# Filler matmuls on TensorE between the dependent steps of the doubling levels and the RWKV chunk-state chain, to keep the PE clock up

A Trainium2 kernel in raw Bass, reviewed for correctness before it was run.

## The reference

~~~python
import jax, jax.numpy as jnp
from jax import lax
import numpy as np
D_MODEL = 1024
BATCH = 1
SEQ = 256
DEPTH = 1
PLE_DIM = 256
HEAD_DIM = 64
FOX_HEADS = 8
RWKV_HEADS = 8
FOX_WIDTH = FOX_HEADS * HEAD_DIM
RWKV_WIDTH = RWKV_HEADS * HEAD_DIM
MIX_WIDTH = FOX_WIDTH + RWKV_WIDTH
Q_BLOCK = 128
DECAY_LORA = 64
ICLR_LORA = 64
GATE_LORA = 128
FOX_IN = 4 * FOX_WIDTH + FOX_HEADS
RWKV_IN = 3 * RWKV_WIDTH + DECAY_LORA + ICLR_LORA + GATE_LORA
IN_WIDTH = FOX_IN + RWKV_IN
FOX_SPLIT_IDX = (FOX_WIDTH, 2 * FOX_WIDTH, 3 * FOX_WIDTH, 4 * FOX_WIDTH)
RWKV_SPLIT_IDX = (RWKV_WIDTH, 2 * RWKV_WIDTH, 3 * RWKV_WIDTH,
                  3 * RWKV_WIDTH + DECAY_LORA, 3 * RWKV_WIDTH + DECAY_LORA + ICLR_LORA)
N_EXPERTS = 32
TOP_K = 4
EXPERT_FF = 1024
SWIGLU_LIMIT = 7.0
SWIGLU_ALPHA = 1.702
MOE_BLOCK = 256
NORM_EPS = 1e-6
GN_EPS = 64e-5
kernel_name = "fox_rwkv7_hybrid_moe_ple_block"
def rmsnorm(x, g):
    xf = x.astype(jnp.float32)
    y = xf * lax.rsqrt(jnp.mean(xf * xf, axis=-1, keepdims=True) + NORM_EPS)
    return (y * g.astype(jnp.float32)).astype(x.dtype)
def token_shift(z):
    return jnp.pad(z[:, :-1], ((0, 0), (1, 0), (0, 0)))
def fox_attention(q, k, v, log_f):
    B, S, H, Dh = q.shape
    nblk = S // Q_BLOCK
    c = jnp.cumsum(log_f, axis=1)
    c_keys = c.transpose(0, 2, 1)
    qb = q.reshape(B, nblk, Q_BLOCK, H, Dh).transpose(1, 0, 2, 3, 4)
    cb = c.reshape(B, nblk, Q_BLOCK, H).transpose(1, 0, 3, 2)
    kpos = jnp.arange(S)
    scale = HEAD_DIM ** -0.5
    def block(args):
        i, q_i, c_i = args
        s = jnp.einsum('bqhd,bkhd->bhqk', q_i, k, preferred_element_type=jnp.float32) * scale
        s = s + (c_i[..., :, None] - c_keys[..., None, :])
        qpos = i * Q_BLOCK + jnp.arange(Q_BLOCK)
        s = jnp.where(kpos[None, :] <= qpos[:, None], s, -jnp.inf)
        pr = jax.nn.softmax(s, axis=-1)
        return jnp.einsum('bhqk,bkhd->bqhd', pr.astype(v.dtype), v)
    out = lax.map(block, (jnp.arange(nblk), qb, cb))
    return out.transpose(1, 0, 2, 3, 4).reshape(B, S, H, Dh)
def rwkv7_recurrence(r, w, k, v, a, b):
    B, S, H, N = r.shape
    def step(state, inp):
        r_t, w_t, k_t, v_t, a_t, b_t = inp
        sa = jnp.einsum('bhvk,bhk->bhv', state, a_t)
        state = (state * w_t[:, :, None, :] + sa[..., None] * b_t[:, :, None, :]
                 + v_t[..., None] * k_t[:, :, None, :])
        return state, jnp.einsum('bhvk,bhk->bhv', state, r_t)
    xs = tuple(t.transpose(1, 0, 2, 3) for t in (r, w, k, v, a, b))
    _, y = lax.scan(step, jnp.zeros((B, H, N, N), jnp.float32), xs)
    return y.transpose(1, 0, 2, 3)
def rwkv7_time_mix(z_all, mu, w0, w2, a0, a2, g2, k_k, k_a, r_k, ln_w, ln_b):
    B, S, _ = z_all.shape
    f32 = jnp.float32
    z = (z_all + (token_shift(z_all) - z_all) * mu).astype(f32)
    r, k, v, zw, za, zg = jnp.split(z, RWKV_SPLIT_IDX, axis=-1)
    w_log = -jax.nn.softplus(-(w0.astype(f32) + jnp.tanh(zw) @ w2.astype(f32))) - 0.5
    decay = jnp.exp(-jnp.exp(w_log))
    a = jax.nn.sigmoid(a0.astype(f32) + za @ a2.astype(f32))
    g = jax.nn.sigmoid(zg) @ g2.astype(f32)
    heads = lambda t: t.reshape(B, S, RWKV_HEADS, HEAD_DIM)
    kk = heads(k * k_k.astype(f32))
    kk = kk / jnp.maximum(jnp.sqrt(jnp.sum(kk * kk, axis=-1, keepdims=True)), 1e-12)
    k = k * (1.0 + (a - 1.0) * k_a.astype(f32))
    rh, kh, vh, ah = heads(r), heads(k), heads(v), heads(a)
    y = rwkv7_recurrence(rh, heads(decay), kh, vh, -kk, kk * ah)
    mean = jnp.mean(y, axis=-1, keepdims=True)
    var = jnp.mean(jnp.square(y - mean), axis=-1, keepdims=True)
    y = ((y - mean) * lax.rsqrt(var + GN_EPS)).reshape(B, S, RWKV_WIDTH)
    y = y * ln_w.astype(f32) + ln_b.astype(f32)
    bonus = jnp.sum(rh * kh * r_k.astype(f32), axis=-1, keepdims=True) * vh
    y = (y + bonus.reshape(B, S, RWKV_WIDTH)) * g
    return y.astype(z_all.dtype)
def moe_ffn(h, w_router, b_router, w_gu, b_gu, w_down, b_down):
    B, S, D = h.shape
    xt = h.reshape(-1, D)
    N = xt.shape[0]
    NK = N * TOP_K
    logits = (xt @ w_router).astype(jnp.float32) + b_router.astype(jnp.float32)
    top_val, top_idx = lax.top_k(logits, TOP_K)
    gates = jax.nn.softmax(top_val, axis=-1)
    flat_e = top_idx.reshape(-1)
    flat_tok = jnp.arange(NK) // TOP_K
    order = jnp.argsort(flat_e)
    e_sorted, tok_sorted, g_sorted = flat_e[order], flat_tok[order], gates.reshape(-1)[order]
    counts = jnp.bincount(flat_e, length=N_EXPERTS)
    group_start = jnp.cumsum(counts) - counts
    padded = ((counts + MOE_BLOCK - 1) // MOE_BLOCK) * MOE_BLOCK
    pad_end = jnp.cumsum(padded)
    pad_start = pad_end - padded
    dest = pad_start[e_sorted] + (jnp.arange(NK) - group_start[e_sorted])
    n_blocks = -(-NK // MOE_BLOCK) + N_EXPERTS
    P = n_blocks * MOE_BLOCK
    pad_tok = jnp.full((P,), N, jnp.int32).at[dest].set(tok_sorted.astype(jnp.int32))
    pad_gate = jnp.zeros((P,), jnp.float32).at[dest].set(g_sorted)
    block_e = jnp.clip(jnp.searchsorted(pad_end, jnp.arange(n_blocks) * MOE_BLOCK, side='right'),
                       0, N_EXPERTS - 1)
    def expert_block(args):
        idx, gt, e = args
        xb = jnp.take(xt, idx, axis=0, mode='fill', fill_value=0)
        hh = (xb @ w_gu[e] + b_gu[e]).astype(jnp.float32)
        glu = jnp.minimum(hh[:, :EXPERT_FF], SWIGLU_LIMIT)
        lin = jnp.clip(hh[:, EXPERT_FF:], -SWIGLU_LIMIT, SWIGLU_LIMIT)
        act = (glu * jax.nn.sigmoid(SWIGLU_ALPHA * glu) * (lin + 1.0)).astype(xt.dtype)
        return (act @ w_down[e] + b_down[e]).astype(jnp.float32) * gt[:, None]
    y_pad = lax.map(expert_block, (pad_tok.reshape(n_blocks, MOE_BLOCK),
                                   pad_gate.reshape(n_blocks, MOE_BLOCK), block_e))
    out = jnp.zeros((N, D), jnp.float32).at[pad_tok].add(y_pad.reshape(P, D), mode='drop')
    return out.astype(h.dtype).reshape(B, S, D)
def setup_inputs(seed: int = 0) -> dict:
    key = jax.random.key(seed)
    ks = iter(jax.random.split(key, 40))
    L = DEPTH
    f32 = jnp.float32
    def nrm(shape, scale):
        return jax.random.normal(next(ks), shape, f32) * scale
    def gain(shape):
        return 1.0 + nrm(shape, 0.05)
    def unif(shape, lo, hi):
        return jax.random.uniform(next(ks), shape, f32, minval=lo, maxval=hi)
    return {
        "x": nrm((BATCH, SEQ, D_MODEL), 1.0),
        "p": nrm((DEPTH, BATCH, SEQ, PLE_DIM), 1.0),
        "mix_norm": gain((L, D_MODEL)),
        "w_in": nrm((L, D_MODEL, IN_WIDTH), D_MODEL ** -0.5),
        "fox_f_bias": unif((L, FOX_HEADS), 1.0, 5.0),
        "fox_q_norm": gain((L, HEAD_DIM)),
        "fox_k_norm": gain((L, HEAD_DIM)),
        "rwkv_mu": unif((L, RWKV_IN), 0.0, 1.0),
        "rwkv_w0": unif((L, RWKV_WIDTH), -6.5, -1.5),
        "rwkv_w2": nrm((L, DECAY_LORA, RWKV_WIDTH), 0.1),
        "rwkv_a0": nrm((L, RWKV_WIDTH), 0.1),
        "rwkv_a2": nrm((L, ICLR_LORA, RWKV_WIDTH), 0.1),
        "rwkv_g2": nrm((L, GATE_LORA, RWKV_WIDTH), GATE_LORA ** -0.5),
        "rwkv_k_k": 0.85 + nrm((L, RWKV_WIDTH), 0.02),
        "rwkv_k_a": 1.0 + nrm((L, RWKV_WIDTH), 0.02),
        "rwkv_r_k": nrm((L, RWKV_HEADS, HEAD_DIM), 0.1),
        "rwkv_ln_w": gain((L, RWKV_WIDTH)),
        "rwkv_ln_b": nrm((L, RWKV_WIDTH), 0.01),
        "w_out": nrm((L, MIX_WIDTH, D_MODEL), MIX_WIDTH ** -0.5),
        "moe_norm": gain((L, D_MODEL)),
        "w_router": nrm((L, D_MODEL, N_EXPERTS), D_MODEL ** -0.5),
        "b_router": nrm((L, N_EXPERTS), 0.01),
        "w_gu": nrm((L, N_EXPERTS, D_MODEL, 2 * EXPERT_FF), D_MODEL ** -0.5),
        "b_gu": nrm((L, N_EXPERTS, 2 * EXPERT_FF), 0.01),
        "w_down": nrm((L, N_EXPERTS, EXPERT_FF, D_MODEL), EXPERT_FF ** -0.5),
        "b_down": nrm((L, N_EXPERTS, D_MODEL), 0.01),
        "ple_norm": gain((L, D_MODEL)),
        "w_ple_gate": nrm((L, D_MODEL, D_MODEL), D_MODEL ** -0.5),
        "w_ple_proj": nrm((L, PLE_DIM, D_MODEL), PLE_DIM ** -0.5),
        "final_norm": gain((D_MODEL,)),
    }
def reference(x, p, mix_norm, w_in, fox_f_bias, fox_q_norm, fox_k_norm, rwkv_mu, rwkv_w0, rwkv_w2,
              rwkv_a0, rwkv_a2, rwkv_g2, rwkv_k_k, rwkv_k_a, rwkv_r_k, rwkv_ln_w, rwkv_ln_b, w_out,
              moe_norm, w_router, b_router, w_gu, b_gu, w_down, b_down, ple_norm, w_ple_gate,
              w_ple_proj, final_norm):
    B, S, _ = x.shape
    for i in range(DEPTH):
        h = rmsnorm(x, mix_norm[i])
        z = h @ w_in[i]
        z_fox, z_rwkv = z[..., :FOX_IN], z[..., FOX_IN:]
        fq, fk, fv, fog, ff = jnp.split(z_fox, FOX_SPLIT_IDX, axis=-1)
        hd = lambda t: t.reshape(B, S, FOX_HEADS, HEAD_DIM)
        q = rmsnorm(hd(fq), fox_q_norm[i])
        k = rmsnorm(hd(fk), fox_k_norm[i])
        log_f = jax.nn.log_sigmoid(ff.astype(jnp.float32) + fox_f_bias[i].astype(jnp.float32))
        fox_out = fox_attention(q, k, hd(fv), log_f).reshape(B, S, FOX_WIDTH) * jax.nn.sigmoid(fog)
        rwkv_out = rwkv7_time_mix(z_rwkv, rwkv_mu[i], rwkv_w0[i], rwkv_w2[i], rwkv_a0[i], rwkv_a2[i],
                                  rwkv_g2[i], rwkv_k_k[i], rwkv_k_a[i], rwkv_r_k[i],
                                  rwkv_ln_w[i], rwkv_ln_b[i])
        x = x + jnp.concatenate([fox_out, rwkv_out], axis=-1) @ w_out[i]
        x = x + moe_ffn(rmsnorm(x, moe_norm[i]), w_router[i], b_router[i], w_gu[i], b_gu[i],
                        w_down[i], b_down[i])
        gate = jax.nn.sigmoid(rmsnorm(x, ple_norm[i]) @ w_ple_gate[i])
        x = x + gate * (p[i] @ w_ple_proj[i])
    return rmsnorm(x, final_norm)
_drawn_inputs = setup_inputs
def setup_inputs(seed=0):
    import zlib
    import numpy as np
    out = dict(_drawn_inputs(seed))
    spreads = {}
    factors = {'fox_q_norm': 3.666,
     'fox_k_norm': 3.784,
     'rwkv_k_k': 2.892,
     'rwkv_ln_b': 4.426,
     'b_gu': 8.0,
     'b_down': 8.0,
     'ple_norm': 6.95}
    for name, (base, spread) in spreads.items():
        noise = np.random.default_rng([zlib.crc32(name.encode()), seed]).standard_normal(out[name].shape)
        drawn = base * np.exp(spread * noise) if base else spread * noise
        out[name] = __import__('jax').numpy.asarray(drawn.astype(out[name].dtype))
    for name, factor in factors.items():
        out[name] = (out[name] * factor).astype(out[name].dtype)
    return out
~~~

## The kernel before

This version passed the check below.

Parts that the change does not touch are left out, as marked.

~~~python
from contextlib import ExitStack
import concourse.bass as bass
from concourse import mybir
F32 = mybir.dt.float32
F16 = mybir.dt.float16
I32 = mybir.dt.int32
ALU = mybir.AluOpType
ACT = mybir.ActivationFunctionType
AX = mybir.AxisListType
P = 128
D = 1024
SEQ = 256
TB = SEQ // P
KD = D // P
PLE = 256
HD = 64
NHEAD = 8
NJ = NHEAD * HD // P
CH = 64
NC = SEQ // CH
NE = 32
TOPK = 4
FF = 1024
KF = FF // P
LIMIT = 7.0
SALPHA = 1.702
EPS = 1e-6
GN_EPS = 64e-5
DECAY = 0.6065306597126334
SLOTS = 64
NCH = SEQ // SLOTS
NITEM = NE + SEQ * TOPK // SLOTS
IW = NITEM + 1
NSLOT = 6
NRAW = 3
WSCALE = 64.0
MARKS = 3
PW = 512
FAR = 1000.0
FOXW, RW0 = NHEAD * HD, 4 * NHEAD * HD + NHEAD
ZP = [(RW0 + 3 * FOXW, 256), (RW0 + FOXW, PW), (RW0, PW), (RW0 + 2 * FOXW, PW),
      (0, PW), (FOXW, PW), (3 * FOXW, PW), (2 * FOXW, PW)]
NPRE = len(ZP) + 2
Z_PIECE = [0] * 2 + [1] * 4 + [2] * 4 + [3] * 4 + [4] * 4 + [5] * 4 + [6] * 4
NZ = len(Z_PIECE)
N_SHIFT = 14
Z_DONE = [2, 6, 10, 14, 18, 22, 26, NZ + 3]
def layout(spec):
    at, out = 0, {}
    for name, n in spec:
        out[name] = (at, at + n)
        at += n
    return out, at
CONST, NCONST = layout([("ident", P), ("blk", P), ("inclT", CH), ("strictT", CH), ("m0", CH)]
                       + [(f"m{k}T", CH) for k in range(6)]
                       + [("eye", CH), ("causal", 3 * P), ("reset", SEQ), ("tri", P), ("ones", SEQ),
                          ("iota_s", 2 * SLOTS), ("delta", NHEAD), ("iota_i", IW), ("thr", 1), ("eval", 1),
                          ("far", P)])
PARAM, NPARAM = layout([("mix", KD), ("ple", KD), ("mu", N_SHIFT), ("w0", NJ), ("a0", NJ), ("k_k", NJ),
                        ("k_a", NJ), ("r_k", NJ), ("ln_w", NJ), ("ln_b", NJ), ("qn", 1), ("kn", 1), ("fb", 1)])
LEVELS = range(1, 6)
_heads = iter([("sc", 0), ("sc", 1)]
              + [x for h in range(NHEAD) for x in [("pt", h), ("o", h)] + [("sc", h + 2)] * (h + 2 < NHEAD)])
def take(n):
    return [x for _, x in zip(range(n), _heads)]
MIX_ORDER = [("vp", 0), ("z", 18), ("bp", 0), ("z", 19), ("kp", 0), ("z", 20), ("ma", 0), ("z", 21), ("mk", 0),
             ("z", 22), ("aa", 0), ("z", 23), ("q", 1), ("z", 24), ("t", 1), ("tt", 1), ("q", 2), ("z", 25),
             ("z", 26), ("t", 2), ("tt", 2), ("q", 3), ("z", 27), ("t", 3), ("tt", 3), ("z", 28), ("q", 4),
             ("qss", 0), ("t", 4), ("kss", 0), ("tt", 4), ("q", 5)]
MIX_ORDER += take(1) + [("tt", 5)] + take(1)
for _c in range(NC):
    MIX_ORDER += [("x", _c)] + take(1) + [("u", _c)] + take(1) + [("d", _c)] + take(1 + _c % 2) + [("y", _c)] + take(2)
MIX_ORDER += take(99)
PE_STEPS = ([f"hT{k}" for k in range(KD)] + ["z0", "z1"] + [f"z{n}" for n in range(2, 6)] + ["uwua"]
            + [f"z{n}" for n in range(6, 10)] + ["g", "ssk"] + [f"z{n}" for n in range(10, 18)] + ["bn"])
PE_STEPS += [f"{kind}{n}" for kind, n in MIX_ORDER]
PE_STEPS += ["mean", "var", "xo0", "xo1", "xo2", "xo3"] + [f"h2T{k}" for k in range(KD)]
PE_STEPS += ["logits", "rank", "rrT", "grT", "count", "pos", "ri", "gi", "ei"]
ON_VECTOR = {"ma": ["at"], "mk": ["mk"], "aa": ["aa", "mq1"], "z": [], "vp": [], "bp": [], "kp": [],
             "qss": ["qn", "ksqf"], "kss": ["kn", "ck0", "ck1"], "x": [], "y": []}
ON_SCALAR = {"vp": ["vp"], "bp": ["bp"], "kp": ["kp"], "qss": ["qrs"], "kss": ["krs"]}
mixv, mixa = [], []
for kind, n in MIX_ORDER:
    mixv += ON_VECTOR.get(kind, [])
    mixa += ON_SCALAR.get(kind, [])
    if kind == "z":
        mixa += [f"z{n}"]
        mixv += ["ffabs"] * (n == NZ) + ["fc", "qsq"] * (n == NZ + 2)
        mixa += ["ffe", "ffl"] * (n == NZ)
    elif kind == "q":
        mixv += [f"mq{n + 1}"] * (n < 5)
        mixa += [f"q{n}"]
    elif kind in ("t", "tt"):
        mixv += [f"{kind}{n}"]
    elif kind == "sc":
        mixv += [f"mx{n}"] + [f"ck{n + 2}"] * (n + 2 < NHEAD)
        mixa += [f"p{n}"]
    elif kind == "pt":
        mixv += [f"pr{n}"]
        mixa += [f"pt{n}"]
    elif kind == "o":
        mixv += [f"o{n}"] * (n % 2)
    elif kind == "u":
        mixv += [f"u{n}"]
    elif kind == "d":
        mixv += [f"s{n}"]
    elif kind in ("x", "y"):
        mixa += [f"{kind}{n}"]
DVE_STEPS = (["init", "rstd0", "hn0", "rstd1", "hn1"] + [f"hT{k}" for k in range(0, KD, 2)]
             + [f"sh{n}" for n in range(6)] + ["ksq", "scan"] + [f"sh{n}" for n in range(6, 10)] + ["kmax", "kk", "bprod"]
             + [f"sh{n}" for n in range(10, 14)] + ["tildes"]
             + mixv + ["cent", "vsq", "mix"] + [f"xo{g}" for g in range(4)]
             + ["rs2", "h2"] + [f"h2T{k}" for k in range(0, KD, 2)]
             + ["lg", "sel", "gr", "rr", "rrT", "valid", "oh", "tabs"])
ACT_STEPS = (["ssq0", "sd0", "ssq1", "sd1"] + [f"hT{k}" for k in range(1, KD, 2)]
             + [f"z{n}" for n in range(6)] + ["lz", "swaa"] + [f"z{n}" for n in range(6, 10)] + ["nk", "exps", "g"]
             + [f"z{n}" for n in range(10, 18)] + mixa
             + ["gsd", "ssq2", "sd2"] + [f"h2T{k}" for k in range(1, KD, 2)] + ["hh", "lex", "grT"])
def fox_rwkv7_moe_ple(nc, t, out):
    with ExitStack() as ctx:
        def sb(name, shape, dt=F32):
            return ctx.enter_context(nc.sbuf_tensor(name, shape, dt))
        def sem(name):
            return ctx.enter_context(nc.semaphore(name))
        PS = ctx.enter_context(nc.psum_tensor("PS", [P, 8, 512], F32))
        PSF = PS[:, :, :].rearrange("p b n -> p (b n)")
# ... lines 127 to 131 left out
        B = sb("B", [P, 15, D])
        FG = sb("FG", [P, NJ, SEQ])
        FV = sb("FV", [P, TB, FOXW])
        rz = sb("rz", [P, 4, SEQ + 4])
        LZ = sb("LZ", [P, 2, SEQ])
# ... lines 137 to 140 left out
        S = sb("S", [P, 2, NJ * HD])
        XU = sb("XU", [P, 2, NJ * HD])
        WC = sb("WC", [P, NJ * NC])
        col = sb("col", [P, 32])
        epsc = sb("epsc", [P, 4])
        EI = sb("EI", [1, 64], I32)
        RI = sb("RI", [P, IW, TB])
        GI = sb("GI", [P, IW, TB])
        bcur = sb("bcur", [P, 16])
        bT = FG[:, :, :].rearrange("p a b -> p (a b)")[:, 0:NE * 16].rearrange("p (e n) -> p e n", n=16)
        def c_(name):
            return con[:, CONST[name][0]:CONST[name][1]]
        def p_(name, i=0):
# ... lines 154 to 166 left out
        QT = xq[:, 0:D].rearrange("p (j t) -> p j t", j=NJ)
        KT = xq[:, D:2 * D].rearrange("p (j t) -> p j t", j=NJ)
        hn = B[:, 0:2, :]
        AR = B[:, 10:12, :].rearrange("p a n -> p (a n)").rearrange("p (g s c) -> p g s c", g=16, s=2)
# ... lines 171 to 185 left out
        fv2 = FV[:, :, :].rearrange("p a b -> p (a b)")
        def half(ap):
            return ap.bitcast(F16)
        HH = half(B[:, 12, :]).rearrange("p (b d) -> p b d", b=TB)
        HL = half(B[:, 13, :]).rearrange("p (b d) -> p b d", b=TB)
        xh, xl, ah, al = (half(fv2[:, a:a + 256]) for a in (0, 256, 512, 768))
        PM = half(rzf[:, 0:TB * SLOTS // 2]).rearrange("p (b t) -> p b t", b=TB)
        PG = rzf[:, 128:128 + 2 * TB * SLOTS].rearrange("p (b t) -> p b t", b=TB)
# ... lines 194 to 198 left out
        R = fv2[:, 0:24 * NE].rearrange("p (s e) -> p s e", e=NE)
        RRT, GRT = lora[:, 0:SEQ], lora[:, SEQ:2 * SEQ]
        SEL4 = lora[:, 2 * SEQ:3 * SEQ].rearrange("p (b n) -> p b n", b=TB)
        OH = lora[:, 768:768 + IW]
        TOP = lora[:, 832:848].rearrange("p (b n) -> p b n", b=TB)
        GTEQ = LZ[:, 0, 0:192]
# ... lines 205 to 240 left out
        TPE_STEPS = ["pp", "t0", "t1"] + [f"gate{g}" for g in range(4)]
        TDVE_STEPS = ["x30", "x31", "hT0", "hT1", "rstd"]
        TACT_STEPS = ["hT0", "ssq0", "hT1", "ssq1", "sd"]
# ... lines 244 to 257 left out
        def _(sp):
# ... lines 259 to 271 left out
            for n, slot, before in ((6, 0, 1), (7, 1, 5), (8, 4, 17), (9, 5, 21)):
                sp.wait_ge(s_pe, pe_at[f"z{before}"])
                src = t[f"wz{n}"] if n < len(ZP) else t["wo"][n - len(ZP)]
                sp.dma_start(ring[:, slot, :], src).then_inc(s_slot[slot], 16)
            for q, before in ((0, 25), (1, NZ + 2), (2, 9)):
                sp.wait_ge(s_pe, pe_at[f"z{before}"])
                sp.dma_start(ring[:, q, :], t["we"][0, q]).then_inc(s_slot[q], 16)
            sp.wait_ge(s_pe, pe_at[f"sc{NHEAD - 1}"])
            sp.dma_start(xq[:, :], t["x"]).then_inc(s_x2, 16)
            sp.wait_ge(s_dve, dve_at[f"o{NHEAD - 1}"])
# ... lines 282 to 314 left out
        def _(pe):
            def fin(mm, name):
                finish(mm, "pe", name)
            ident = c_("ident")
            blk = c_("blk")
            pe.wait_ge(s_in, 32)
            for b in range(TB):
                pe.wait_ge(s_dve, dve_at[f"hn{b}"])
                for k in range(KD):
                    mm = pe.transpose(PS[:, k, b * P:(b + 1) * P], hn[:, b, k * P:(k + 1) * P], ident)
                    if b == TB - 1:
                        fin(mm, f"hT{k}")
            pe.wait_ge(s_act, act_at[f"hT{KD - 1}"])
            pe.wait_ge(s_dve, dve_at[f"hT{KD - 2}"])
            def z(n):
                if n >= 4:
                    pe.wait_ge(s_act, act_at[f"z{n - 4}"])
                piece = Z_PIECE[n] if n < NZ else 7
                first = n >= NZ or n == 0 or Z_PIECE[n - 1] != piece
                if first and n != NZ:
                    pe.wait_ge(s_slot[piece % NSLOT], 16 * (piece // NSLOT + 1))
                if n == NZ:
                    pe.wait_ge(s_aux, 64)
                width = ZP[piece][1]
                w = ring[:, piece % NSLOT, 0:KD * width].rearrange("p (k c) -> p k c", k=KD)
                at = (n - Z_PIECE.index(piece)) * P if n < NZ else 0
                for k in range(KD):
                    flags = dict(start=(k == 0), stop=(k == KD - 1))
                    if n < NZ:
                        mm = pe.matmul(bank(n % 4, SEQ), w[:, k, at:at + P], hT[:, k, :], **flags)
                    elif n == NZ:
                        mm = pe.matmul(PS[0:NHEAD, n % 4, 0:SEQ], wff[:, k, :], hT[:, k, :], **flags)
                    else:
                        b = n - NZ - 1
                        mm = pe.matmul(bank(n % 4), hT[:, k, b * P:(b + 1) * P], w[:, k, :], **flags)
                fin(mm, f"z{n}")
            def sums(b0, src, name):
                for j in range(NJ):
                    mm = pe.matmul(PS[:, b0 + j // 2, (j % 2) * SEQ:(j % 2 + 1) * SEQ], blk, src[:, j, :],
                                   start=True, stop=True)
                fin(mm, name)
            for n in range(6):
# ... lines 357 to 359 left out
            for j in range(NJ):
                cols = slice((j % 2) * SEQ, (j % 2 + 1) * SEQ)
                pe.matmul(PS[:, 4 + j // 2, cols], lora[0:64, j * P:(j + 1) * P], LZ[0:64, 0, :], start=True, stop=True)
                mm = pe.matmul(PS[:, 6 + j // 2, cols], lora[64:P, j * P:(j + 1) * P], LZ[64:P, 0, :],
                               start=True, stop=True)
            fin(mm, "uwua")
            for n in range(6, 10):
                z(n)
            pe.wait_ge(s_act, act_at["swaa"])
            for j in range(NJ):
                mm = pe.matmul(PS[:, 4 + j // 2, (j % 2) * SEQ:(j % 2 + 1) * SEQ],
                               lora[:, FOXW + j * P:FOXW + (j + 1) * P], LZ[:, 1, :], start=True, stop=True)
            fin(mm, "g")
            pe.wait_ge(s_dve, dve_at["ksq"])
            sums(6, b4(7), "ssk")
            for n in range(10, 18):
                z(n)
            pe.wait_ge(s_dve, dve_at["bprod"])
            pe.wait_ge(s_act, act_at["nk"])
            sums(6, b4(7), "bn")
            def per_head(b0, lhs, rhs, n=CH):
                for g in range(16):
                    for h2 in range(2):
                        rows = slice(64 * h2, 64 * h2 + 64)
                        f = PSF[rows, b0 * 512 + g * n:b0 * 512 + (g + 1) * n]
                        mm = pe.matmul(f, lhs(rows, g), rhs(rows, g), start=True, stop=True)
                return mm
            def eye(rows, g):
                return con[rows, CONST["ident"][0] + rows.start:CONST["ident"][0] + rows.stop]
            def blocks(i):
                return lambda rows, g: b16(i)[rows, g, :]
            pe.wait_ge(s_dve, dve_at["tildes"])
            pe.wait_ge(s_act, act_at["g"])
            def ar(rows, g):
                return AR[rows, g, :, :].rearrange("p s c -> p (s c)")
            def matrices(kind):
                if kind == "vp":
                    fin(per_head(4, blocks(2), eye), "vp0")
                elif kind == "bp":
                    fin(per_head(6, blocks(4), eye), "bp0")
                elif kind == "kp":
                    pe.wait_ge(s_act, act_at["vp"])
                    fin(per_head(4, blocks(1), eye), "kp0")
                elif kind == "ma":
                    pe.wait_ge(s_act, act_at["kp"])
                    fin(per_head(4, blocks(4), ar, 2 * CH), "ma0")
                elif kind == "mk":
                    pe.wait_ge(s_dve, dve_at["at"])
                    fin(per_head(4, blocks(1), ar, 2 * CH), "mk0")
                elif kind == "aa":
                    pe.wait_ge(s_dve, dve_at["mk"])
                    fin(per_head(4, lambda rows, g: AR[rows, g, 0, :], blocks(4)), "aa0")
                elif kind == "qss":
                    pe.wait_ge(s_dve, dve_at["qsq"])
                    pe.wait_ge(s_act, act_at[f"z{NZ + 2}"])
                    sums(0, rzf.rearrange("p (j t) -> p j t", j=NJ), "qss0")
                elif kind == "kss":
                    pe.wait_ge(s_dve, dve_at["ksqf"])
                    sums(2, rzf.rearrange("p (j t) -> p j t", j=NJ), "kss0")
            def level(kind, k):
                if kind == "q":
                    pe.wait_ge(s_dve, dve_at[f"tt{k - 1}" if k > 1 else "mq1"])
                    fin(per_head(4, blocks(1), blocks(8)), f"q{k}")
                elif kind == "t":
                    pe.wait_ge(s_act, act_at[f"q{k}"])
                    fin(per_head(6, blocks(14), blocks(4)), f"t{k}")
                else:
                    pe.wait_ge(s_act, act_at[f"q{k}"])
                    fin(per_head(4, blocks(4), blocks(14)), f"tt{k}")
            def head(kind, h):
                j, rows = h // 2, slice(64 * (h % 2), 64 * (h % 2) + 64)
                dec = slice(rows.start, rows.start + 40)
                if kind == "sc":
                    pe.wait_ge(s_dve, dve_at[f"ck{h}"])
                    for b in range(TB):
                        o = PS[:, h % 2, b * P:(2 * b + 1) * P]
                        n = (b + 1) * P
                        pe.matmul(o, QT[rows, j, b * P:(b + 1) * P], KT[rows, j, 0:n], start=True, stop=False)
                        mm = pe.matmul(o, CQ[dec, b * P:(b + 1) * P], CKh[dec, 0:n], start=False, stop=True)
                elif kind == "pt":
                    pe.wait_ge(s_dve, dve_at[f"pr{h}"])
                    for i in range(3):
                        mm = pe.transpose(PS[:, 2, i * P:(i + 1) * P], att[:, h % 2, i * P:(i + 1) * P], ident)
                else:
                    pe.wait_ge(s_act, act_at[f"pt{h}"])
                    if h % 2 == 0 and h >= 2:
                        pe.wait_ge(s_dve, dve_at[f"o{h - 1}"])
                    v = slice(h * HD, (h + 1) * HD)
                    pe.matmul(PS[rows, 3, 0:P], FV[:, 0, v], lzf[:, 0:P], start=True, stop=True)
                    pe.matmul(PS[rows, 3, P:2 * P], FV[:, 0, v], lzf[:, P:2 * P], start=True, stop=False)
                    mm = pe.matmul(PS[rows, 3, P:2 * P], FV[:, 1, v], lzf[:, 2 * P:3 * P], start=False, stop=True)
                fin(mm, f"{kind}{h}")
            def state(kind, c):
                def both(b0, pairs):
                    for j in range(NJ):
                        g = j * NC + c
                        for h2 in range(2):
                            rows = slice(64 * h2, 64 * h2 + 64)
                            for i, (lhs, rhs) in enumerate(pairs):
                                mm = pe.matmul(PS[rows, b0, j * 64:(j + 1) * 64], lhs(rows, g, j), rhs(rows, g, j),
                                               start=(i == 0), stop=(i == len(pairs) - 1))
                    return mm
                def blk_(i):
                    return lambda rows, g, j: b16(i)[rows, g, :]
                def of(x, s):
                    return lambda rows, g, j: x[rows, s, j * 64:(j + 1) * 64]
                def ar_(s):
                    return lambda rows, g, j: AR[rows, g, s, :]
                if kind == "x":
                    if c == 0:
                        pe.wait_ge(s_dve, dve_at["tt5"])
                    else:
                        pe.wait_ge(s_dve, dve_at[f"s{c - 1}"])
                    mm = both(4, [(ar_(0), of(S, c % 2)), (blk_(2), blk_(3))])
                elif kind == "u":
                    pe.wait_ge(s_act, act_at[f"x{c}"])
                    mm = both(5, [(blk_(14), of(XU, 0))])
                elif kind == "d":
                    pe.wait_ge(s_dve, dve_at[f"u{c}"])
                    mm = both(7, [(blk_(6), of(XU, 1)), (blk_(7), blk_(3))])
                else:
                    if c:
                        pe.wait_ge(s_act, act_at[f"y{c - 1}"])
                    mm = both(6, [(of(S, c % 2), ar_(1)), (of(XU, 1), blk_(12)), (blk_(3), blk_(13))])
                fin(mm, f"{kind}{c}")
            for kind, n in MIX_ORDER:
                if kind == "z":
                    z(n)
                elif kind in ("q", "t", "tt"):
                    level(kind, n)
                elif kind in ("sc", "pt", "o"):
                    head(kind, n)
                elif kind in ("x", "u", "d", "y"):
                    state(kind, n)
                else:
                    matrices(kind)
            def w_out(g, first):
                q, b = g // 2, g % 2
                w = ring[:, 4 + q, :].rearrange("p (k c) -> p k c", k=KD)
                for k in range(NJ) if first else range(NJ, KD):
                    mm = pe.matmul(bank(g), mixT[:, k, b * P:(b + 1) * P], w[:, k, :],
                                   start=(k == 0), stop=(k == KD - 1))
                return mm
            pe.wait_ge(s_act, act_at[f"y{NC - 1}"])
            sums(4, b4(8), "mean")
            pe.wait_ge(s_dve, dve_at[f"o{NHEAD - 1}"])
            pe.wait_ge(s_slot[4], 32)
            w_out(0, True)
            pe.wait_ge(s_dve, dve_at["vsq"])
            sums(6, b4(1), "var")
            w_out(1, True)
            pe.wait_ge(s_slot[5], 32)
            w_out(2, True)
            w_out(3, True)
            pe.wait_ge(s_dve, dve_at["mix"])
            for g in range(4):
                fin(w_out(g, False), f"xo{g}")
            pe.wait_ge(s_dve, dve_at["h2"])
            for k in range(KD):
                if k >= 4:
                    if k % 2:
                        pe.wait_ge(s_act, act_at[f"h2T{k - 4}"])
                    else:
                        pe.wait_ge(s_dve, dve_at[f"h2T{k - 4}"])
                for b in range(TB):
                    mm = pe.transpose(PS[:, 4 + k % 4, b * P:(b + 1) * P], H2[:, b, k * P:(k + 1) * P], ident)
                fin(mm, f"h2T{k}")
            pe.wait_ge(s_act, act_at[f"h2T{KD - 1}"])
            pe.wait_ge(s_dve, dve_at[f"h2T{KD - 2}"])
            for b in range(TB):
                for k in range(KD):
                    mm = pe.matmul(PS[:, 0, b * NE:(b + 1) * NE], h2T[:, k, b * P:(b + 1) * P], wr[:, k, :],
                                   start=(k == 0), stop=(k == KD - 1))
            fin(mm, "logits")
            pe.wait_ge(s_dve, dve_at["sel"])
            pe.matmul(PS[:, 1, 0:NE], c_("tri"), R[:, 2, :], start=True, stop=True)
            pe.matmul(PS[:, 1, NE:2 * NE], c_("tri"), R[:, 3, :], start=True, stop=False)
            fin(pe.matmul(PS[:, 1, NE:2 * NE], c_("ones")[:, 0:P], R[:, 2, :], start=False, stop=True), "rank")
            def rows4(i):
                return R[:, i:i + 4, :].rearrange("p a b -> p (a b)")
            pe.wait_ge(s_dve, dve_at["rr"])
            for b in range(TB):
                mm = pe.transpose(PS[:, 2, b * P:(b + 1) * P], rows4(4 + 4 * b), ident)
            fin(mm, "rrT")
            for b in range(TB):
                mm = pe.transpose(PS[:, 3, b * P:(b + 1) * P], rows4(12 + 4 * b), ident)
            fin(mm, "grT")
            for b in range(TB):
                mm = pe.matmul(PS[:, 4, 0:1], SEL4[:, b, :], c_("ones")[:, 0:1], start=(b == 0), stop=(b == 1))
            fin(mm, "count")
            pe.wait_ge(s_dve, dve_at["valid"])
            fin(pe.matmul(PS[:, 5, 0:1], c_("tri"), col[:, 20:21], start=True, stop=True), "pos")
            pe.wait_ge(s_dve, dve_at["oh"])
            pe.wait_ge(s_act, act_at["grT"])
            for b in range(TB):
                mm = pe.matmul(PS[:, 6, b * 64:b * 64 + IW], RRT[:, b * P:(b + 1) * P], OH, start=True, stop=True)
            fin(mm, "ri")
            for b in range(TB):
                mm = pe.matmul(PS[:, 7, b * 64:b * 64 + IW], GRT[:, b * P:(b + 1) * P], OH, start=True, stop=True)
            fin(mm, "gi")
            pe.matmul(PS[0:1, 1, 0:IW], c_("eval"), OH, start=True, stop=True)
            fin(pe.matmul(PS[0:1, 1, NITEM + 1:NITEM + 2], col[:, 20:21], c_("ones")[:, 0:1], start=True, stop=True), "ei")
            pe.wait_ge(s_dve, dve_at["tabs"])
            pe.wait_ge(s_bd, 16)
            for b in range(TB):
                for q in range(2):
                    mm = pe.matmul(bank(2 * q + b), GRT[0:NE, b * P:(b + 1) * P], bdn[:, q * 512:(q + 1) * 512],
                                   start=True, stop=True)
            for n in range(MARKS):
                mm = pe.matmul(bank(4), zpad[:, 0:P], zpad, start=True, stop=True)
                mm.then_inc(s_used, 1)
            def gather(n):
# ... lines 572 to 578 left out
            def scatter():
                for b in range(TB):
                    for q in range(2):
                        rows = slice(64 * q, 64 * q + 64)
                        mm = pe.matmul(bank(2 * q + b), GTs[rows, b * P:(b + 1) * P], ysb[rows, :],
                                       start=False, stop=False, skip_group_check=True)
                mm.then_inc(s_scat, 1)
            def parts(q):
                w = half(ring[:, NRAW + q % NRAW, :]).rearrange("p (s k c) -> p s k c", s=2, k=KD)
                return w[:, 0], w[:, 1]
            gather(1)
            last_item = pe.value_load(EI[0:1, NITEM + 1:NITEM + 2], min_val=NE - 1, max_val=NITEM - 1)
            def item(i, last=False):
                pe.wait_ge(s_xl, i + 1)
                for q in range(4):
                    wh, wl = parts(q)
                    pe.wait_ge(s_lo, 6 * i + (q + 1))
                    for f in range(4):
# ... lines 597 to 599 left out
                        for k in range(KD):
                            slots = slice(k * SLOTS, (k + 1) * SLOTS)
                            pe.matmul(o, wh[:, k, cols], xh[:, slots], start=(k == 0), stop=False)
                            pe.matmul(o, wh[:, k, cols], xl[:, slots], start=False, stop=False)
                            mm = pe.matmul(o, wl[:, k, cols], xh[:, slots], start=False, stop=(k == KD - 1))
                    mm.then_inc(s_used, 1)
                pe.wait_ge(s_glu, i + 1)
# ... lines 607 to 611 left out
                for b in range(TB):
                    mm = pe.transpose(PS[:, 5, b * P:(b + 1) * P], PG[:, b, :], ident)
                mm.then_inc(s_gtp, 1)
                pe.wait_ge(s_eact, i + 1)
                for q in range(4, 6):
# ... lines 617 to 619 left out
                    for k in range(KF):
                        slots = slice(k * SLOTS, (k + 1) * SLOTS)
                        pe.matmul(o, ah[:, slots], wh[:, k, :], start=(k == 0), stop=False)
                        pe.matmul(o, ah[:, slots], wl[:, k, :], start=False, stop=False)
                        mm = pe.matmul(o, al[:, slots], wh[:, k, :], start=False, stop=(k == KF - 1))
                    mm.then_inc(s_used, 1)
            with pe.Fori(0, last_item) as i:
                item(i)
            item(last_item, last=True)
            pe.wait_ge(s_ysb, last_item + 2)
            pe.wait_ge(s_gt, last_item + 2)
# ... lines 631 to 638 left out
            for b in range(TB):
                pe.wait_ge(s_tdve, tdve_at[f"x3{b}"])
                for k in range(KD):
                    mm = pe.transpose(PS[:, b + 2 * (k // 4), k % 4 * P:(k % 4 + 1) * P],
                                      xs[:, b, k * P:(k + 1) * P], ident)
                finish(mm, "tpe", f"t{b}")
            for b in range(TB):
# ... lines 646 to 654 left out
        def _(act):
# ... lines 656 to 676 left out
            def z(n):
# ... lines 678 to 688 left out
                elif n == NZ:
                    fin(act.activation(tmp8[:, 0, :], PS[0:NHEAD, n % 4, 0:SEQ], ACT.Identity,
                                       bias=p_("fb")[0:NHEAD, :]), f"z{n}")
                else:
                    fin(act.activation(FV[:, n - NZ - 1, :], bank(n % 4), ACT.Copy), f"z{n}")
            for n in range(6):
# ... lines 695 to 720 left out
            for kind, n in MIX_ORDER:
# ... lines 722 to 738 left out
                elif kind == "q":
                    pe_done(f"q{n}")
                    fin(act.activation(B[:, 4, :], two(4), ACT.Copy), f"q{n}")
                elif kind == "sc":
                    act.wait_ge(s_dve, dve_at[f"mx{n}"])
                    a, m, u = att[:, n % 2, :], 22 + 2 * (n % 2), 26 + 2 * (n % 2)
                    act.activation(a[:, 0:P], a[:, 0:P], ACT.Exp, bias=col[:, m:m + 1], accum_out=col[:, u:u + 1])
                    fin(act.activation(a[:, P:3 * P], a[:, P:3 * P], ACT.Exp, bias=col[:, m + 1:m + 2],
                                       accum_out=col[:, u + 1:u + 2]), f"p{n}")
                elif kind == "pt":
                    pe_done(f"pt{n}")
                    if n:
                        pe_done(f"o{n - 1}")
                    fin(act.activation(lzf, PS[:, 2, 0:3 * P], ACT.Copy), f"pt{n}")
                elif kind == "x":
                    pe_done(f"x{n}")
# ... lines 755 to 761 left out
            def high(i, q):
                act.wait_ge(s_slot[q % NRAW], 32 * i + (16 * ((2, 2, 1)[q % NRAW] + q // NRAW + 1)))
                if not isinstance(i, int):
                    act.wait_ge(s_used, 6 * i + (q + MARKS - 2))
                act.activation(half(ring[:, NRAW + q % NRAW, 0:2048]), ring[:, q % NRAW, :], ACT.Copy,
                               scale=WSCALE).then_inc(s_hi, 1)
            high(0, 0)
# ... lines 769 to 795 left out
            last_item = act.value_load(EI[0:1, NITEM + 1:NITEM + 2], min_val=NE - 1, max_val=NITEM - 1)
            def item(i, last=False):
                output(6 * i + (MARKS))
                high(i, 3)
# ... lines 800 to 808 left out
            with act.Fori(0, last_item) as i:
                item(i)
            item(last_item, last=True)
            output(6 * last_item + (6 + MARKS))
            def fin_t(ins, name):
# ... lines 814 to 841 left out
        def _(v):
# ... lines 843 to 856 left out
            def bc(name, g=16):
                return c_(name).unsqueeze(1).to_broadcast([P, g, CH])
            v.memset(epsc[:, 0:1], EPS)
            v.memset(epsc[:, 1:2], GN_EPS)
# ... lines 861 to 872 left out
            def shift(n):
                dst = LZ[:, n, :] if n < 2 else b4((1, 0, 2)[(n - 2) // 4])[:, (n - 2) % 4, :]
                act_done(f"z{n}")
                link(tt(dst, rz[:, n % 4, 0:SEQ], rz[:, n % 4, 1:SEQ + 1], ALU.subtract))
# ... lines 877 to 885 left out
            for j in range(NJ):
                ins = v.tensor_tensor_scan(b4(8)[:, j, :], c_("reset"), b4(3)[:, j, :], 0.0, ALU.mult, ALU.add)
            link(ins)
            fin(tt(B[:, 3, :], B[:, 8, :], B[:, 3, :], ALU.subtract), "scan")
# ... lines 890 to 925 left out
            def decay_rows(h):
                if h >= 2:
                    pe_done(f"sc{h - 2}")
                a = CONST["delta"][0] + h
                dec = slice(64 * (h % 2), 64 * (h % 2) + 40)
                fin(v.tensor_scalar(CKh[dec, :], CK[dec, :], con[dec, a:a + 1], None, ALU.mult), f"ck{h}")
            for kind, n in MIX_ORDER:
                if kind == "z" and n == NZ:
                    link(v.memset(lora[:, 0:2 * SEQ], 0.0))
                    for a in (0, 64):
# ... lines 936 to 940 left out
                    fin(v.tensor_scalar(tmp8[:, 2, :], tmp8[:, 0, :], 0.0, None, ALU.min), "ffabs")
                elif kind == "z" and n == NZ + 2:
                    act_done("ffl")
                    link(tt(tmp8[:, 0, :], tmp8[:, 2, :], tmp8[:, 1, :], ALU.subtract))
                    link(v.tensor_tensor_scan(CQ[0:8, :], c_("ones")[0:8, :], tmp8[:, 0, :], 0.0, ALU.mult, ALU.add))
                    v.tensor_copy(CQ[64:72, :], CQ[0:8, :])
                    v.tensor_scalar(CK[96:104, :], CQ[0:8, :], -1.0, None, ALU.mult)
# ... lines 948 to 966 left out
                elif kind == "aa":
# ... lines 968 to 972 left out
                    mask_level(1)
                elif kind == "q" and n < 5:
                    mask_level(n + 1)
                elif kind == "t":
                    pe_done(f"t{n}")
                    fin(tt(B[:, 8, :], two(6), B[:, 8, :], ALU.add), f"t{n}")
                elif kind == "tt":
                    pe_done(f"tt{n}")
                    fin(tt(B[:, 14, :], two(4), B[:, 14, :], ALU.add), f"tt{n}")
                elif kind == "sc":
                    pe_done(f"sc{n}")
                    if n >= 2:
                        pe_done(f"pt{n - 2}")
                    a, m = att[:, n % 2, :], 22 + 2 * (n % 2)
                    link(tt(a, PS[:, n % 2, 0:3 * P], c_("causal"), ALU.add))
                    v.tensor_reduce(col[:, m:m + 1], a[:, 0:P], AX.X, ALU.max)
                    link(v.tensor_reduce(col[:, m + 1:m + 2], a[:, P:3 * P], AX.X, ALU.max))
                    fin(v.tensor_scalar(col[:, m:m + 2], col[:, m:m + 2], -1.0, None, ALU.mult), f"mx{n}")
                    if n + 2 < NHEAD:
                        decay_rows(n + 2)
                elif kind == "pt":
                    act_done(f"p{n}")
                    a, u = att[:, n % 2, :], 26 + 2 * (n % 2)
                    link(v.reciprocal(col[:, u:u + 2], col[:, u:u + 2]))
                    v.tensor_scalar(a[:, 0:P], a[:, 0:P], col[:, u:u + 1], None, ALU.mult)
                    fin(v.tensor_scalar(a[:, P:3 * P], a[:, P:3 * P], col[:, u + 1:u + 2], None, ALU.mult), f"pr{n}")
                elif kind == "o" and n % 2:
                    pe_done(f"o{n}")
                    j = n // 2
# ... lines 1002 to 1025 left out
            def low(i, q):
                hi, lo = (half(ring[:, NRAW + q % NRAW, a:a + 2048]) for a in (0, 2048))
                v.wait_ge(s_hi, 6 * i + (q + 1))
                v.scalar_tensor_tensor(out=lo, in0=ring[:, q % NRAW, :], scalar=WSCALE, in1=hi,
# ... lines 1030 to 1053 left out
            LG = R[:, 0:2, :]
# ... lines 1055 to 1067 left out
            for b in range(TB):
                ins = v.tensor_tensor_scan(cum[:, b, :], c_("ones")[:, 0:NE], eq[:, b, :], 0.0, ALU.mult, ALU.add)
            link(ins)
            for b in range(TB):
# ... lines 1072 to 1074 left out
            SEL = R[:, 2:4, :]
            fin(tt(SEL, cum, gt, ALU.add), "sel")
            act_done("lex")
            EX = R[:, 20:22, :]
# ... lines 1079 to 1090 left out
            RT = R[:, 22:24, :]
            link(v.scalar_tensor_tensor(out=RT, in0=PS[:, 1, 0:2 * NE].rearrange("p (b e) -> p b e", b=TB), scalar=FAR,
                                        in1=SEL, op0=ALU.add, op1=ALU.mult))
            for b in range(TB):
                ins = tt(R[:, 4 + 4 * b:8 + 4 * b, :], RT[:, b, :].unsqueeze(1).to_broadcast([P, NCH, NE]),
                         c_("far").rearrange("p (c e) -> p c e", c=NCH), ALU.add)
            fin(ins, "rr")
            pe_done("rrT")
# ... lines 1099 to 1125 left out
            LINKS = 6
            last_item = v.value_load(EI[0:1, NITEM + 1:NITEM + 2], min_val=NE - 1, max_val=NITEM - 1)
            def item(i, last=False):
                e = v.value_load(EI[0:1, bass.ds(i, 1)], min_val=0, max_val=NE - 1)
                n = [0]
# ... lines 1131 to 1236 left out
def kernel(**inputs):
# ... lines 1238 to 1249 left out
    R_, K_, V_, L_ = mu[0:512], mu[512:1024], mu[1024:1536], mu[1536:1792]
    prm = np.zeros((P, NPARAM), np.float32)
    for name, w in [("mix", cols(a["mix_norm"][0])), ("ple", cols(a["ple_norm"][0])),
# ... lines 1253 to 1256 left out
                    ("qn", np.tile(a["fox_q_norm"][0], 2)[:, None]), ("kn", np.tile(a["fox_k_norm"][0], 2)[:, None])]:
# ... lines 1258 to 1276 left out
    for name, w in host.items():
        w = np.ascontiguousarray(w)
        arrays[f"in_{name}"] = w
        t[name] = nc.dram_tensor(f"in_{name}", w.shape, mybir.dt.from_np(w.dtype), kind="ExternalInput").ap()
    out = nc.dram_tensor("out_0", (SEQ, D), F32, kind="ExternalOutput").ap()
# ... lines 1282 to 1285 left out
~~~

## The change

The RWKV part runs a long chain of small matmuls, each waiting on VectorE or ScalarE, and the PE array idles in those waits and falls back to its slow clock. The change adds `keep_clock(b, n)`, which issues `n` short fp16 matmuls of constants into the last 128 columns of a PSUM bank that is not in use at that moment. The results are never read. A `CLOCK` table sets how many fillers go before the kinds of step that get them, and the bank alternates between 7 and 5 according to which one VectorE is reading.

~~~diff
--- before.py
+++ after.py
@@ -75,8 +75,9 @@
             + [f"z{n}" for n in range(6, 10)] + ["g", "ssk"] + [f"z{n}" for n in range(10, 18)] + ["bn"])
 PE_STEPS += [f"{kind}{n}" for kind, n in MIX_ORDER]
 PE_STEPS += ["mean", "var", "xo0", "xo1", "xo2", "xo3"] + [f"h2T{k}" for k in range(KD)]
 PE_STEPS += ["logits", "rank", "rrT", "grT", "count", "pos", "ri", "gi", "ei"]
+CLOCK = {"x": 12, "u": 10, "d": 8, "y": 0, "sc": 0, "pt": 0, "o": 6, "q": 12, "t": 8, "tt": 4}
 ON_VECTOR = {"ma": ["at"], "mk": ["mk"], "aa": ["aa", "mq1"], "z": [], "vp": [], "bp": [], "kp": [],
              "qss": ["qn", "ksqf"], "kss": ["kn", "ck0", "ck1"], "x": [], "y": []}
 ON_SCALAR = {"vp": ["vp"], "bp": ["bp"], "kp": ["kp"], "qss": ["qrs"], "kss": ["krs"]}
 mixv, mixa = [], []
@@ -415,8 +416,12 @@
                     sums(0, rzf.rearrange("p (j t) -> p j t", j=NJ), "qss0")
                 elif kind == "kss":
                     pe.wait_ge(s_dve, dve_at["ksqf"])
                     sums(2, rzf.rearrange("p (j t) -> p j t", j=NJ), "kss0")
+            def keep_clock(b, n):
+                for _ in range(n):
+                    pe.matmul(PS[:, b, 3 * P:4 * P], half(ident[:, 0:64]), half(c_("ones")[:, 0:64]),
+                              start=True, stop=True)
             def level(kind, k):
                 if kind == "q":
                     pe.wait_ge(s_dve, dve_at[f"tt{k - 1}" if k > 1 else "mq1"])
                     fin(per_head(4, blocks(1), blocks(8)), f"q{k}")
@@ -481,9 +486,19 @@
                     if c:
                         pe.wait_ge(s_act, act_at[f"y{c - 1}"])
                     mm = both(6, [(of(S, c % 2), ar_(1)), (of(XU, 1), blk_(12)), (blk_(3), blk_(13))])
                 fin(mm, f"{kind}{c}")
+            in_state = u_read = False
             for kind, n in MIX_ORDER:
+                if kind == "q" and n > 1:
+                    pe.wait_ge(s_dve, dve_at[f"t{n - 1}"])
+                    keep_clock(7, CLOCK[kind])
+                elif kind == "t":
+                    keep_clock(7, CLOCK[kind])
+                elif (kind, n) == ("x", 0) or in_state:
+                    in_state = True
+                    keep_clock(7 if u_read else 5, CLOCK.get(kind, 0))
+                    u_read = (u_read or kind == "u") and kind != "d"
                 if kind == "z":
                     z(n)
                 elif kind in ("q", "t", "tt"):
                     level(kind, n)
~~~

## The check

The check is the build for the chip, then a run in the instruction-level simulator with its race detector on. The run must end, and the outputs must be finite and agree with the reference within bounds. The ways it can end:

A. it passes
B. a data race: two accesses to the same memory (SBUF, PSUM or DRAM) that nothing orders, a PSUM bank conflict among them
C. a semaphore race: a wait that different increments can meet, or an increment or clear that is not ordered with a wait and can change what the wait sees
D. deadlock or hang: instructions wait on each other for ever, whether the build finds the cycle, the simulator stops, or the run times out
E. NaN or inf turns up in an output or on the way
F. wrong values: finite, but they differ from the reference by more than the check allows
G. a read of memory that was never written or still holds another tile's data, or an access out of bounds
H. the build refuses the kernel: no space, an operand or instruction that the hardware rules do not allow, or a check of the builder such as low-precision accumulation
I. the chip stops the program with an error

## The review, before the run

The fillers read only constants and nobody reads their result. What matters is therefore whether bank 5 or 7 is still being read when they write `PS[:, b, 3 * P:4 * P]`, columns 384 to 511 on all partitions.

**Operands.** `half(ident[:, 0:64])` and `half(c_("ones")[:, 0:64])` are fp16 views of shape [128, 128], so the output is [128, 128] in fp32 and fits one bank. The fp32 pattern of 1.0 splits into fp16 0 and 1.875, so values are finite. The constants are loaded before use (`pe.wait_ge(s_in, 32)`). fp16 matmuls of bitcast views already exist in the kernel. No build rule is broken.

**Accumulation bits.** `start=True` clears the bits of the whole bank. No group is open in bank 5 or 7 at any filler. The two-step groups of `sc` and `o` are in banks 0, 1 and 3, and each `both` group closes before the next filler.

**Semaphores.** No increments are added. The one new wait, on `t{n-1}`, is for a VectorE step whose PE input was issued earlier, and the old wait on `tt{n-1}` is later still. There is no deadlock and no count moves.

**Bank 7 in the levels.** `t{k}` fills banks 6 and 7 through `per_head(6, ...)`, and VectorE reads them as `two(6)`. Before `q{n}`, n > 1, the new wait on `t{n-1}` closes that read. Before `t{n}`, the preceding `q{n}` waited on `tt{n-1}`, which follows `t{n-1}` in VectorE's order. Before `t1`, `aa` waited on `mk` and `q1` on `mq1`, so the reads of bank 7 are over. This is safe.

**Bank 7 in the chain.** It is used from after `u{c}` up to the filler before `d{c}`. `x{c}` waited on `s{c-1}`, so the previous `d` has been read. For c = 0 the wait on `t4` before `q5` covers it. This is safe.

**Bank 5 in the chain after the first `u`.** `d{c}` waits on VectorE's `u{c}`, and `u_read` becomes false only after `d`. Later fillers in bank 5, including those before the trailing `o` steps, follow that wait. The `mean` sums into banks 4 and 5 come later on the same engine.

**Bank 5 on entry to the chain.** This is the place that deserves the least trust. `MIX_ORDER` here is `q5`, `sc0`, `tt5`, `sc1`, `x0`. `tt5` is `per_head(4, blocks(4), blocks(14))`: 16 groups of 64 columns, 1024 columns, which is all of banks 4 and 5. VectorE reads it with `tt(B[:, 14, :], two(4), B[:, 14, :], ALU.add)`, 1024 columns wide, so bank 5 columns 384 to 511 are among them.

At `("x", 0)` `u_read` is False, so `keep_clock(5, 12)` is issued first. Only afterwards does `state("x", 0)` run `pe.wait_ge(s_dve, dve_at["tt5"])`.

The waits PE made before the filler do not help. `tt5` waits on ScalarE's `q5`, and `sc1` waits on `ck1`. `ck1` belongs to the `kss` step and precedes `tt4` and `tt5` on VectorE. On VectorE the order is `mx0`, `ck2`, `tt5`, so nothing PE has observed implies that the read is finished.

Twelve PE writes are thus unordered against a VectorE read of the same bytes and bank. The four matmuls of `sc1` lie between, but they are only a delay. The Trainium skill's page "PSUM — Partial Sum Buffer" says such a same-bank, same-quadrant overlap is a collision, with no arbitration by the hardware. If the write lands first, `B[:, 14, :]` takes wrong values, but the race detector should report the missing order before that matters.

Chances: A 5%, B 90%, C 0.5%, D 0.5%, E 0.5%, F 2%, G 0.5%, H 0.5%, I 0.5%.

Forecast: B

## The result

The version failed with a data race.

~~~text
PsumBankConflict: PSUM bank conflict (core 0): DVE READ(PS) and the earlier PE WRITE(PS) both use PSUM bank 5, partitions 0-31, and nothing orders them: the earlier instruction is PE instruction #1014 and engine DVE is only synchronized with PE instructions through #1000. Two engines may not access one 2048-byte PSUM bank within the same 32-partition quadrant at the same time, reads included and whether or not their bytes overlap (here partitions 0-127 on PE and 0-127 on DVE): the bank is one single-ported RAM per partition and the hardware does not arbitrate. On trn2 the NEFF runs to completion and NRT reports TRAINIUM_NC_ERROR_TYPE_PSUM_COLLISION (NRT_EXEC_COMPLETED_WITH_ERR, code 1004), a colliding read can return corrupted data and a colliding Activation or DVE write is mostly dropped; measured for every pairing of a PE write, an Activation read or write and a DVE read or write in one block, clean across quadrants and across banks. Order the two with a semaphore wait, or put them on different banks. (neuron-cc's scheduler fences such pairs, in a pass concourse does not run; Tile serializes the accesses to each PSUM bank.)
Prior Instruction I-1282 :  PE Matmult out=[dt.float32@PS_set+2944:[[4096, 128], [1, 128]]] in=[dt.float16@con_set+3328:[[4470, 128], [1, 128]], dt.float16@con_set:[[4470, 128], [1, 128]]] start_tensor_calc=True stop_tensor_calc=True tile_size=(128, 128) tile_position=(0, 0) 
Current Instruction I-3642 : DVE TensorTensor wait:S[tensor_steps_done]>=64 out=[dt.float32@B_set+14336:[[15360, 128], [1, 1024]]] in=[dt.float32@PS_set+2048:[[4096, 128], [1, 1024]], dt.float32@B_set+14336:[[15360, 128], [1, 1024]]] op=AluOpType.add  update:S[vector_steps_done]++1
~~~

## The repair

A later version passed the same check. Against the failing version:

~~~diff
--- before.py
+++ after.py
@@ -488,22 +488,22 @@
                     mm = both(6, [(of(S, c % 2), ar_(1)), (of(XU, 1), blk_(12)), (blk_(3), blk_(13))])
                 fin(mm, f"{kind}{c}")
             in_state = u_read = False
             for kind, n in MIX_ORDER:
                 if kind == "q" and n > 1:
                     pe.wait_ge(s_dve, dve_at[f"t{n - 1}"])
                     keep_clock(7, CLOCK[kind])
                 elif kind == "t":
                     keep_clock(7, CLOCK[kind])
-                elif (kind, n) == ("x", 0) or in_state:
-                    in_state = True
+                elif in_state:
                     keep_clock(7 if u_read else 5, CLOCK.get(kind, 0))
                     u_read = (u_read or kind == "u") and kind != "d"
+                in_state = in_state or kind == "x"
                 if kind == "z":
                     z(n)
                 elif kind in ("q", "t", "tt"):
                     level(kind, n)
                 elif kind in ("sc", "pt", "o"):
                     head(kind, n)
                 elif kind in ("x", "u", "d", "y"):
                     state(kind, n)
                 else:
~~~

## Why

**The fault.** The first filler of the state chain runs one wait too early. In the trip for `("x", 0)` the loop takes `elif (kind, n) == ("x", 0) or in_state:` with `u_read` still False. It therefore issues `keep_clock(7 if u_read else 5, CLOCK.get(kind, 0))`, which is twelve matmuls into bank 5. Only afterwards does `state("x", 0)` run `pe.wait_ge(s_dve, dve_at["tt5"])`.

**What bank 5 holds then.** `tt5` is `per_head(4, blocks(4), blocks(14))`. Its 16 groups of 64 columns fill banks 4 and 5. VectorE reads all 1024 columns with `fin(tt(B[:, 14, :], two(4), B[:, 14, :], ALU.add), f"tt{n}")`. VectorE's wait on `tt5` orders the product before the add. Nothing orders the add before the filler.

**Matching the message.**
- The write at `PS_set+2944` is 5 × 512 + 384, the last 128 columns of bank 5, with fp16 operands from `con_set`. That is a filler.
- The read at `PS_set+2048` over 1024 columns covers banks 4 and 5. Its output `B_set+14336` is 14 × 1024, so it is `B[:, 14, :]`.
- Counting `PE_STEPS` gives 30 for `bn`, 62 for `q5`, 63 for `sc0` and 64 for `tt5`. The wait `S[tensor_steps_done]>=64` is therefore the wait on `tt5`, and the add is the one of level 5.
- VectorE is synchronized through PE instruction #1000, which fits the end of `tt5`. The write is #1014. Between the two come the four matmuls of `sc1` and then the fillers.

The bytes overlap as well as the bank. Columns 896 to 1023 of the read are groups 14 and 15. By `g = j * NC + c` these are heads 6 and 7 in chunks 2 and 3.

**Why no earlier wait helps.** Before the fillers PE waited on ScalarE's `q5` for `tt5`, and on `ck1` for `sc1`. On VectorE `ck1` comes with `kss`, ahead of `tt4` and `tt5`, so passing it says nothing about the add.

**The repair.** Two lines act together. The branch becomes `elif in_state:`, and `in_state = in_state or kind == "x"` is set after it in the same trip. The trip for `x0` now issues no filler. The next trip is `pt0` with a count of 0, and the first real fillers are the ten before `u0`. By then PE has passed the wait on `tt5` inside `state("x", 0)`.

This cures the race: the read is ordered before the write on every path, at the price of the twelve fillers before `x0`. For chunks 1 to 3 the fillers before `x` stay, because `in_state` is already True; there `d` of the previous chunk has waited on VectorE's `u`. The `q` and `t` branches, the `keep_clock` call and the `u_read` line appear only as context and are unchanged.

Putting the `x0` fillers into bank 7 should also be ordered, since the wait on `t4` before `q5` closes the last VectorE read there. That was not run.

**Not settled.** The message does not name which of the twelve fillers is #1014, but counting on from the end of `tt5` at #1000, past the four matmuls of `sc1`, makes it the tenth. The message names the PE write as the earlier instruction in the simulator, but no output of the failing version is shown.

## On a chip

Yes, it can do harm on a chip. The Trainium skill's page "PSUM — Partial Sum Buffer" says a TensorE write overlapping a VectorE read in one bank and quadrant raises `PSUM_COLLISION` and can return wrong data, and by the code a filler that lands entirely before the add replaces groups 14 and 15 of `tt5`, which would be wrong values with no collision. Whether the timing on a chip brings either about was not run.

## The review in hindsight

The review was right in letter and in place. The step that decided it was expanding `MIX_ORDER` at the entry to the chain into `q5`, `sc0`, `tt5`, `sc1`, `x0`, and then noticing that `keep_clock(5, 12)` is issued before the wait inside `state("x", 0)`.

It then checked whether an earlier wait could stand in, and closed that with VectorE's own order: `ck1` precedes `tt4` and `tt5`, while `mx0` and `ck2` come just before `tt5`. The message agrees: wait value 64 is `tt5`, the write is in the last 128 columns of bank 5, and the read spans banks 4 and 5.

Its finding that the other bank 5 and bank 7 uses are ordered is consistent with the repaired version passing with those fillers unchanged. No real flaw stands out.

## What to carry to other kernels

When dummy work is inserted in front of a step, it runs before the waits inside that step, so those waits do not protect it; list the waits the engine has already passed. For each bank it writes, find the reads and writes by other engines, before it and after it, and the wait that orders each against it. Check the first trip separately, because the previous user of the bank there may belong to the phase before. PSUM must be guarded by bank and quadrant, even when the written result is never read.
